# A change to a kernel

A Trainium2 kernel in raw Bass. Each change is traced through the code before it is run; then its result is given, and at the end why.

## The inputs

From the reference program:

~~~python
D_MODEL = 2048
BATCH = 1
SEQ = 256
DEPTH = 1
EPS = 1e-6
NSA_HEAD_DIM = 128
NSA_HEADS = D_MODEL // 256
NSA_KV_GROUPS = 2
NSA_HPG = NSA_HEADS // NSA_KV_GROUPS
NSA_WIDTH = NSA_HEADS * NSA_HEAD_DIM
NSA_KV_WIDTH = NSA_KV_GROUPS * NSA_HEAD_DIM
CMP_BLOCK = 32
CMP_STRIDE = 16
SLC_BLOCK = 64
SLC_TOPK = 16
WINDOW = 512
Q_BLOCK = 128
SEL_BIG = 1e6
RWKV_HEAD_DIM = 64
RWKV_HEADS = D_MODEL // 128
RWKV_WIDTH = RWKV_HEADS * RWKV_HEAD_DIM
W_RANK = 64
A_RANK = 64
G_RANK = 160
LNX_EPS = 64e-5
NSA_COLS = NSA_WIDTH + 6 * NSA_KV_WIDTH + 3 * NSA_HEADS
RWKV_COLS = 3 * RWKV_WIDTH + W_RANK + A_RANK + G_RANK
IN_COLS = NSA_COLS + RWKV_COLS
MIX_WIDTH = NSA_WIDTH + RWKV_WIDTH
MEM_TOKENS = 256
MEM_HEADS = 4
MEM_HEAD_DIM = D_MODEL // MEM_HEADS
N_GROUPS = 4
EXPERTS_PER_GROUP = 8
N_EXPERTS = N_GROUPS * EXPERTS_PER_GROUP
TOP_K_INNER = 2
EXPERT_FF = 256
kernel_name = "hymba_nsa_rwkv7_hiermoe_layer"
~~~

The reference program's inputs, by name, type and shape:

~~~text
x: float32 [1, 256, 2048]
mem: float32 [1, 256, 2048]
ln1_g: float32 [1, 2048]
w_in: float32 [1, 2048, 5944]
cmp_pos_k: float32 [1, 32, 128]
cmp_w1_k: float32 [1, 4096, 128]
cmp_w2_k: float32 [1, 128, 128]
cmp_pos_v: float32 [1, 32, 128]
cmp_w1_v: float32 [1, 4096, 128]
cmp_w2_v: float32 [1, 128, 128]
nsa_norm_g: float32 [1, 1024]
rwkv_mu: float32 [1, 3360]
rwkv_w0: float32 [1, 1024]
rwkv_w_up: float32 [1, 64, 1024]
rwkv_a0: float32 [1, 1024]
rwkv_a_up: float32 [1, 64, 1024]
rwkv_g_up: float32 [1, 160, 1024]
rwkv_k_k: float32 [1, 1024]
rwkv_k_a: float32 [1, 1024]
rwkv_r_k: float32 [1, 16, 64]
rwkv_lnx_g: float32 [1, 1024]
rwkv_lnx_b: float32 [1, 1024]
w_out: float32 [1, 2048, 2048]
ln_mem_g: float32 [1, 2048]
ln2_g: float32 [1, 2048]
wq_mem: float32 [1, 2048, 2048]
wk_mem: float32 [1, 2048, 2048]
wv_mem: float32 [1, 2048, 2048]
wo_mem: float32 [1, 2048, 2048]
ln3_g: float32 [1, 2048]
router_group_w: float32 [1, 2048, 4]
router_group_b: float32 [1, 4]
router_expert_w: float32 [1, 2048, 32]
router_expert_b: float32 [1, 32]
moe_w_gate: float32 [1, 32, 2048, 256]
moe_w_up: float32 [1, 32, 2048, 256]
moe_w_down: float32 [1, 32, 256, 2048]
lnf_g: float32 [2048]
~~~

## The kernel

This version passes the check below. Parts that the changes do not touch are left out, as marked.

~~~python
from contextlib import ExitStack
import concourse.bass as bass
from concourse import mybir
F32 = mybir.dt.float32
F32R = mybir.dt.float32r
I32 = mybir.dt.int32
ALU = mybir.AluOpType
ACT = mybir.ActivationFunctionType
AX = mybir.AxisListType
P = 128
T, D = 256, 2048
NT = T // P
NC = D // P
# ... lines 14 to 25 left out
RW = 1024
# ... lines 27 to 32 left out
UC = 256
# ... lines 34 to 38 left out
class Progress:
    def __init__(self, sem, steps):
        self.sem, self.steps, self.n = sem, list(steps), 0
        self.value = {k: i + 1 for i, k in enumerate(self.steps)}
# ... lines 43 to 49 left out
def decoder_layer(nc, x_in, mem, ln1_g, w_in, cmp_pos_k, cmp_w1_k, cmp_w2_k, cmp_pos_v, cmp_w1_v,
# ... lines 51 to 55 left out
    with ctx:
        def sem(name):
            return ctx.enter_context(nc.semaphore(name))
# ... lines 59 to 63 left out
        def over(name, at, *dims, dtype=F32R):
            return nc.alloc_sbuf_tensor_at(name, [P, *dims], dtype, offset=arena_base + 4 * at)
# ... lines 66 to 83 left out
        UN = NC * UC
        fixed = Region(0, FIXED)
        ring = fixed.take(RING, UN)
        hT_at = fixed.at
        hT = fixed.take(NC, T)
        concat_at = fixed.at
# ... lines 90 to 103 left out
        x_slot = over("tokens", start, NT, D, dtype=F32)
# ... lines 105 to 127 left out
        first_square_junk = over("first_square_junk", -(-r1.at // 8) * 8, NT, D, dtype=mybir.dt.bfloat16)
# ... lines 129 to 144 left out
        blk = over("compress_blocks", piece_at[-1], 2, CMP, 32, dtype=F32)
        r1.at = piece_at[4] + 2 * PW
# ... lines 147 to 149 left out
        zer = over("zeros", r1.at, P)[:, :]
        r1.take(P)
        diag_at = r1.at
        dg = over("norm_diagonals", diag_at, NT, P, dtype=F32)
# ... lines 154 to 171 left out
        w1_home = (kmT.rearrange("p c t -> p (c t)"), over("compress_v_weights", sm_at, UN, dtype=F32)[:, :])
# ... lines 173 to 177 left out
        hid_hi = (over("hidden_hi_low_chunks", concat_at, 8, T), over("hidden_hi_high_chunks", HI, 8, T))
        hid_lo = over("hidden_lo_chunks", hT_at, NC, T)
        pieces = [over(f"piece{i}", at, 2, PW) for i, at in enumerate(piece_at)]
        mem_square_junk = over("mem_square_junk", sm_at + UN, D, dtype=mybir.dt.bfloat16)[:, :]
        r3 = Region(keep2, ARENA)
        rwkv_hi = over("rwkv_outputs_hi", start, NC // 2, T)
        square_junk = over("square_junk", start + NC // 2 * T, NT, D, dtype=mybir.dt.bfloat16)
# ... lines 185 to 192 left out
        qmT = over("memory_queries", start, NC, T, dtype=F32)
# ... lines 194 to 196 left out
        units_at = (keep2 - UN, 0, UN, 2 * UN, 3 * UN, concat_at, ARENA - UN, hT_at)
        expert_unit = [over(f"expert_unit{i}", at, UN, dtype=F32)[:, :] for i, at in enumerate(units_at)]
        h3 = over("h3_by_chunk", start, NC, 2, NT, P)
        hs = over("entries_by_expert", start, NC, 2 * T, dtype=F32)
        r5 = Region(x_end, ARENA - UN)
        lnp, rb = r5.take(NC), r5.take(36)
        hs_pair = over("pair_entries", -(-r5.at // 8) * 8, NC, P, dtype=F32)
        rw, iota_e, not_before = r5.take(NC, 36), r5.take(2 * T), r5.take(P)
        ones, minus, lgT = r5.take(P), r5.take(P), r5.take(T)
        by_tile, upto, lg = r5.take(2, NE), r5.take(2, NE), r5.take(2, 36)
        rtmp, both_sums = r5.take(2, NE), r5.take(36)
        first_entry, last_entry, entry_sum = r5.take(2), r5.take(2), r5.take(2)
        r5.take(-(-(x_end + NC + 36) // 8) * 8 + NC * P - r5.at)
        r5.at = -(-r5.at // 8) * 8
        def take_over(name, *dims):
            v = over(name, r5.at, *dims)
            r5.take(*dims)
            return v
        late_square_junk = over("late_square_junk", entries_end, 2, NT, 512, dtype=mybir.dt.bfloat16)
        osp = [take_over(f"down_hi_lo_{i}", 2, 512) for i in range(2)]
        hid = r5.take(FF)
        thm = r5.take(FF)
        tTs = over("hidden_turned", entries_end + 2 * NT * P, 2, 2, P, dtype=F32)
        G = over("slot_onehots", r5.at, NT, 4 * CAP, dtype=F32)
        r5.take(NT, 4 * CAP)
        Gt = over("scatter_onehots", entries_end, 2, NT, P)
        G_all = over("entry_onehots", entries_end, NT, 2 * T)
        slot_weight, half_factor, factor2 = r5.take(2), r5.take(2), r5.take(2)
        round_weights, round_pos = r5.take(NT, 3), r5.take(NT, 2)
        assert r3.at <= ARENA - 2 * UN
        def gate_up_unit(i):
            return expert_unit[i].rearrange("p (g c n) -> p g c n", g=2, n=FF)
        def down_unit(i):
            return expert_unit[i].rearrange("p (c n) -> p c n", n=D)
        def unit_of(p, kind, e):
            if p >= NPAIR - 2 and kind == 2 or p == NPAIR - 1 and kind == 1:
                return 6 * NPAIR - (6 if kind == 1 else 4 if p < NPAIR - 1 else 2) + e
            if kind == 2:
                return 6 * p + 6 + e
            return 6 * p - (2 if p else 0) + (4 if p and kind else 2 * kind) + e
        assert sorted(unit_of(p, k, e) for p in range(NPAIR) for k in range(3) for e in range(2)) == list(range(6 * NPAIR))
        lspl = [over(f"loop_split{i}", at, 2, HU) for i, at in
                enumerate((2 * UN, 3 * UN, ARENA - 2 * UN, ARENA - UN))]
        over_hT, over_concat = over("act_over_hT", hT_at, NC, T), over("act_over_concat", concat_at, NC, T)
        lnf = expert_unit[unit_of(NPAIR - 1, 0, 0) % NSLOT][:, 0:D]
        final_junk = over("final_square_junk", units_at[unit_of(NPAIR - 1, 0, 0) % NSLOT] + D, 8, 512,
                          dtype=mybir.dt.bfloat16)
        iota_r = r5.take(CAP)
        entry, late_entry = r5.take(2, NE), r5.take(2, NE)
        edge, base = r5.take(NE), r5.take(NE)
        gd_, ge, geq, goh = (r5.take(2, NGR) for _ in range(4))
        rmax, rtop, pg, m2, e2, w1_, w2_ = (r5.take(2) for _ in range(7))
        d8, eq8, o1, o2, c8 = (r5.take(2, EPG) for _ in range(5))
        comb = r5.take(2, NPAIR, 3)
        routed, posm = r5.take(2, NE), r5.take(2, NE)
        wtie = r5.take(EPG)
        osum = r5.take(2)
        ioti = small_i[:, 0:P]
        base_i = small_i[:, P // 2:P // 2 + NE]
        count_i = ctx.enter_context(nc.sbuf_tensor("visit_counts", [P, 4], I32))
        def slot(s):
            return ring[:, s, :]
        def unit_kc(s):
            return slot(s).rearrange("p (c n) -> p c n", n=UC)
        c_ln1, c_lnm, c_ln2, c_nsa, c_w0, c_a0, c_kk, c_ka, c_rk, c_lg, c_lb = (
            0, 16, 32, 48, 56, 64, 72, 80, 88, 96, 104)
        c_ln3 = 112
        c_mu, c_posk, c_posv = 128, 156, 188
        def col(i):
            return prm[:, i:i + 1]
        bank = [ctx.enter_context(nc.psum_tensor(f"bank{i}", [P, 512], F32)) for i in range(8)]
        def b2(i, n=2):
            return bank[i][:, :].rearrange("p (a b) -> p a b", a=n)
        win = w_in[0].rearrange("(c p) n -> p c n", p=P)
        R0 = NSA_COLS
        units = []
        def wcols(w, c0):
            return w[:, :, c0:c0 + UC]
        units.append(("misc", win, R0 + 3 * RW))
        units.append(("misc2", win, None))
        def rkv(g):
            for j in range(3):
                units.append((("rkv", g, j), win, R0 + j * RW + g * UC))
# ... lines 280 to 295 left out
        for w, i in mem_units:
            units.append(((w, i), wkm if w == "mk" else wvm, i * UC))
# ... lines 298 to 302 left out
        index = {k: n for n, k in enumerate(keys)}
        LOOPS = (("wout", w_out[0]), ("wq", wq_mem[0]), ("wo", wo_mem[0]))
        NLU = D // UC
# ... lines 306 to 356 left out
            k for g in range(NGRP) for k in
            [("X0", g, 0), ("AM", g, 1, 0), ("X0", g, 1), ("AM", g, 1, 1)]
            + [("AM", g, lv) for lv in LV if lv > 1]])
        SUMMED = {"na": 16, "n2": 24, "n3": 32, "nf": 40}
        squared = sem("act_squared")
        NORMS = ("n1", "nm", "na", "n2", "n3")
        fills = {k: (4 if k == "na" else 8) for k in NORMS}
        act_n = Progress(sem("act_norm"), [k for n in NORMS + ("nf",) for k in ([("n1", q, tt) for tt in range(NT) for q in ("sq", "sqrt")]
                                               if n == "n1" else ([] if n in SUMMED else [(n, "sq")]) + [(n, "sqrt")])])
        dve_n = Progress(sem("dve_norm"), [k for n in NORMS for k in
                                           ([("n3", "out", 0), ("n3", "out", 1), ("n3", "var"), ("n3", "out", 2),
                                             ("n3", "out", 3), ("n3", "factor")] + [("n3", "out", f) for f in range(4, 8)]
                                            if n == "n3" else
                                            [(n, "var"), (n, "factor" if n == "n2" else "diag")] * (n != "n1")
                                            + [("n1", k, tt) for tt in range(NT) for k in ("var", "diag")] * (n == "n1")
                                            + [(n, "out", f) for f in range(fills[n]) if n == "n1"])]
                         + [("nf", "var")] + [("nf", "out", f) for f in range(8)])
        act_h1 = Progress(sem("tokens_hi"), range(8))
        act_mh = Progress(sem("mem_hi"), range(8))
        dve_ml = Progress(sem("mem_lo"), range(8))
        pe_n = Progress(sem("pe_norm"), [(n, f) for n in NORMS for f in range(fills[n])])
        HT = [(h, tt) for h in range(NH) for tt in range(NT)]
        NHT = len(HT)
        pe_a = Progress(sem("pe_nsa"), ["h", "sum", "kv"] + [
            k for i in range(NHT + 2) for k in
            ([("s", i)] if i < NHT else []) + ([("t", i - 1)] if 0 < i <= NHT else [])
            + ([("o", i - 2)] if i > 1 else [])])
        dve_a = Progress(sem("dve_nsa"), ["cube", "gelu", "kcmp"] + [
            k for i in range(NHT) for k in (("m", i), ("p", i))])
        act_a = Progress(sem("act_nsa"), ["hcw", "hc", "th"] + [
            k for i in range(NHT + 2) for k in
            ([("e", i)] if i < NHT else []) + ([("t", i - 1)] if 0 < i <= NHT else [])
            + ([("o", i - 2)] if i > 1 else [])])
        pool_a = Progress(sem("pool_nsa"), ["blk"])
        pe_loop = sem("pe_loop")
        loop_full = [sem(f"loop_raw_full{i}") for i in range(2)]
# ... lines 393 to 398 stand in the diff
        def loop_source(wv_, n, i, s):
            if n == 1:
                return wv_[:, :, bass.ds((2 * i + s) * UC, UC)]
            k = NC // 2 * (s ^ (n == 0))
            return wv_[:, k:k + NC // 2, bass.ds((2 * i) * UC, WC)]
        def loop_slot(n, s):
            return unit_kc(s) if n == 1 else slot(s).rearrange("p (c n) -> p c n", n=WC)
        MEM_ORDER = [("s", 0), ("s", 1), ("t", 0), ("s", 2), ("o", 0), ("t", 1), ("s", 3), ("o", 1),
                     ("t", 2), ("t", 3), ("o", 2), ("o", 3)]
        pe_m = Progress(sem("pe_mem"), [k for w, h in MEM_ORDER
                                        for k in ([(w, h, 0), (w, h, 1)] if w == "s" else [(w, h)])])
        dve_m = Progress(sem("dve_mem"), [k for h in range(MH) for k in
                                          [("m", h, 0), ("m", h, 1), ("p", h, 0), ("p", h, 1)]])
        act_m = Progress(sem("act_mem"), [k for w, h in MEM_ORDER
                                          for k in ([("e", h, 0), ("e", h, 1)] if w == "s" else [(w, h)])])
        def score_bank(h, tt):
            return bank[2 - 2 * (h % 2) + tt]
        def turned_bank(h):
            return bank[4 + 3 * (h % 2)]
        def output_banks(h):
            return (2, 3) if h % 2 else (5, 6)
        pe_r = Progress(sem("pe_router"), ["flat", "logits", "pos", "cnt"])
        dve_r = Progress(sem("dve_router"), ["h3lo", "flat", "gd", "goh", "m2", "routed", "all", "base", "posm", "ovi", "weights"])
        act_r = Progress(sem("act_router"), [("h3hi", i) for i in range(NLU // 2)] + ["flat", "ge", "e2"])
        unit_full = [sem(f"expert_unit{i}_full") for i in range(NSLOT)]
        pe_gu, pe_dq = sem("moe_gate_up_half"), sem("moe_down_quarter")
        last_down = [[sem(f"last_down{k}_quarter{q}_full") for q in range(4)] for k in range(2)]
        onehot_g = sem("moe_slot_onehot")
        pe_hs, act_hs, dve_hs = sem("moe_gathered"), sem("moe_gathered_odd"), sem("moe_gathered_even")
        act_pair, dve_pair, pool_pair = sem("moe_first_pair_odd"), sem("moe_first_pair_even"), sem("moe_pair_copied")
        pe_gt, dve_gt = sem("moe_slots_known"), sem("moe_slots_copied")
        act_th, dve_h1, dve_hid = sem("moe_tanh"), sem("moe_hidden_1"), sem("moe_hidden")
        pe_trh, act_tT = sem("moe_hidden_transposed"), sem("moe_hidden_copied")
        act_os, dve_os = sem("moe_down_hi"), sem("moe_down_lo")
        pe_sc, dve_sc = sem("moe_scattered"), sem("moe_added")
        over_full, over_done = sem("round_weights_full"), sem("round_pair_done")
# ... lines 435 to 439 left out
        SRC_NA, SRC_N2, SRC_MEM = 1, 5, 13
# ... lines 441 to 468 left out
        def piece_half(p, part):
# ... lines 470 to 472 left out
            return piece_buffer(p)[:, part, :].rearrange("p (c n) -> p c n", n=UC if keys[n][0] in TOKMAJOR else P)
# ... lines 474 to 495 left out
        def _(sp):
            def load(n):
                key, src, c0 = units[n]
                if n >= 2:
                    sp.wait_ge(piece_lo, 4 * (n - 2) + 4)
                if key == "misc2":
                    sp.dma_start(raw_unit(n)[:, :, 32:56], win[:, :, 2560:2584]).then_inc(s_gates, 16)
                    src, dst = win[:, :, R0 + 3 * RW + 256:R0 + 3 * RW + 288], raw_unit(n)[:, :, 0:32]
                else:
                    src, dst = wcols(src, c0), raw_unit(n)
                sp.dma_start(dst, src).then_inc(raw_full[n % 2], 16)
# ... lines 507 to 512 left out
            for w, r, n in rows:
                src = (rwkv_r_k[0].rearrange("(a b) d -> a (b d)", b=2) if w is None
                       else w[0].rearrange("(a b) -> a b", b=P))
                sp.dma_start(tA[r:r + n, 0, 0:P], src).then_inc(s_prm, 16)
# ... lines 517 to 543 left out
            for i, (w) in enumerate((cmp_w1_k, cmp_w1_v)):
                sp.dma_start(w1_home[i].rearrange("p (l f) -> p l f", l=CMP),
                             w[0].rearrange("(l d) f -> d l f", d=HD)).then_inc(s_w1[i], 16)
            for i, w in enumerate((cmp_w2_k, cmp_w2_v)):
# ... lines 548 to 550 left out
            def load_unit(expert, kind, i, full):
                if kind < 2:
                    for gu, src in enumerate((moe_w_gate, moe_w_up)):
                        w = src[0, bass.ds(expert, 1)].rearrange("e (p c) n -> p (e c) n", p=P)
                        sp.dma_start(gate_up_unit(i)[:, gu], w[:, kind * (NC // 2):kind * (NC // 2) + NC // 2, :])\
                            .then_inc(full, 16)
                else:
                    w = moe_w_down[0, bass.ds(expert, 1)].rearrange("e (c p) n -> p (e c) n", p=P)
# ... lines 559 to 563 left out
            for n, (_, w) in enumerate(LOOPS):
# ... lines 565 to 651 left out
        def _(pe):
            PASSES = ((0, 0), (0, 1), (1, 0))
            def hidden_x(part, c):
                return hid_lo[:, c] if part else hid_hi[c // 8][:, c % 8]
            def product(k):
# ... lines 657 to 668 left out
                if key == "misc2":
# ... lines 670 to 672 left out
                    for t, (x_, w_) in enumerate(PASSES):
                        mm = pe.matmul(b[0:56, 0:T], w(w_)[:, c % 4, :], hidden_x(x_, c),
# ... lines 675 to 678 left out
                if key[0] in TOKMAJOR:
                    if r == 0:
                        pe.matmul(b2(n % 2, 4), zer, bc(zer.unsqueeze(1), 4, P), start=True, stop=False)
                    half = k % 8 // 4
                    c = 4 * (p % 4) + k % 4
                    for x_, w_ in PASSES:
                        mm = pe.matmul(b[:, half * UC:half * UC + UC], hidden_x(x_, c)[:, half * P:half * P + P],
                                       w(w_)[:, k % 4, :], start=False, stop=r == 2 * NC - 1 and x_ == 1)
                else:
                    half, c = divmod(r, NC)
                    for t, (x_, w_) in enumerate(PASSES):
                        mm = pe.matmul(b[:, half * T:half * T + T], w(w_)[:, k % 8, :], hidden_x(x_, c),
# ... lines 691 to 699 left out
            def norm_transpose(name, f, src, by, free, place=part):
# ... lines 701 to 703 left out
                for j in range(4):
                    c = 4 * c4 + j
                    mm = pe.matmul(bank[4 + f % 4][:, j * P:j * P + P], src[:, tt, c * P:c * P + P], by[:, tt, :],
                                   start=True, stop=True)
                mm.then_inc(*pe_n.mark((name, f)))
            def token_transpose(name, f, added, free):
                tt, c4 = part(f)
                pe.wait_ge(out_loop, added + f + 3)
# ... lines 712 to 735 left out
            def head_sums(b, src):
                for pi in range(2):
                    for tt in range(NT):
                        at = 2 * (NT * pi + tt)
                        mm = pe.matmul(bank[b][:, at:at + 2], src[:, pi, tt * P:tt * P + P], heads2, start=True, stop=True)
                return mm
            def head_spread(b, src):
                for pi in range(2):
                    for tt in range(NT):
                        o = slice(tt * P, tt * P + P)
                        mm = pe.transpose(b2(b)[:, pi, o], src[:, pi, o], ident)
                return mm
            for g in range(NGRP):
# ... lines 749 to 774 left out
                for tt in range(NT):
                    for k, c, pi in pairs(tt):
                        for r in HEADS:
                            pe.matmul(b2(2 + 2 * tt, 4)[r, k, :].rearrange("p (a b) -> p a b", a=2),
# ... lines 779 to 785 left out
                for tt in range(NT):
                    for k, c, pi in pairs(tt):
                        for r in HEADS:
                            mm = pe.matmul(b2(3 + 3 * tt, 4)[r, k, :].rearrange("p (a b) -> p a b", a=2),
# ... lines 790 to 792 left out
                for lv in LV:
# ... lines 794 to 799 left out
                    for k in range(8):
                        for r in HEADS:
                            mm = pe.matmul(b2(2, 8)[r, k, :], AM[r, k // 4, k % 4, :], X[r, 0, k // 4, k % 4, :],
# ... lines 803 to 808 left out
                    if lv < 5:
                        for k in range(8):
                            for r in HEADS:
                                mm = pe.matmul(b2(5, 8)[r, k, :], X[r, 1, k // 4, k % 4, :], Ps[r, k // 4, k % 4, :],
                                               start=True, stop=True)
                        mm.then_inc(*pe_rw.mark(("X", g, lv, 0)))
                    for k in range(8):
                        for r in HEADS:
                            mm = pe.matmul(b2(7, 8)[r, k, :], Ps[r, k // 4, k % 4, :], X[r, 1, k // 4, k % 4, :],
# ... lines 818 to 988 left out
                if 0 < i <= NHT:
                    nsa_transposes(i - 1)
                    gap2()
                if i > 1:
                    nsa_values(i - 2)
                    gap2()
            gap2()
            pe.wait_ge(*dve_n.at(("na", "diag")))
            for f in range(4):
                norm_transpose("na", f, ya, dg, None)
            pe.wait_ge(*act_proj.at(keys[-1]))
            pe.nop().then_inc(out_loop, 2)
            def looped_tokens(n, src, src_ready, turn=0):
                for q in range(PAIRS):
                    pe.wait_ge(out_loop, n * NLU + max(2, 2 * q))
                    for s in range(2):
                        for h in range(2):
                            pe.wait_ge(loop_lo, 4 * q + 2 * (NLU * n + s) + h + 1)
                            pe.wait_ge(src_lo, src_ready[s])
                            for half in range(2):
                                b = bank[2 * (q % 2) + half][:, :]
                                for c in range(NC // 4):
                                    cc = NC // 2 * (s ^ turn) + NC // 4 * h + c
                                    for k, (x_, y_) in enumerate(PASSES):
                                        end = s + h == 2 and c == NC // 4 - 1 and k == 2
                                        mm = pe.matmul(b, src(x_, cc)[:, half * P:half * P + P],
                                                       lspl[2 * s + h][:, y_, c * WC:c * WC + WC],
                                                       start=s + h + c + k == 0, stop=end)
                                if s + h == 2 and half == 0:
                                    mm.then_inc(pe_first, 1)
                        mm.then_inc(pe_loop, 1)
            def looped_turned(n, src, src_ready):
                with pe.Fori(0, NLU // 2) as i:
                    for s in range(2):
                        pe.wait_ge(out_loop, n * NLU + s + 1 + 2 * i)
                        for h in range(2):
# ... lines 1025 to 1036 stand in the diff
                    return over_concat[:, c, :]
# ... lines 1038 to 1047 stand in the diff
                for tt in range(NT):
                    if h >= 2:
                        pe.wait_ge(*act_m.at(("e", h - 2, tt)))
                    for j in range(4):
                        mm = pe.matmul(score_bank(h, tt)[:, 0:T], qmT[:, 4 * h + j, tt * P:tt * P + P],
                                       kmT[:, 4 * h + j, :], start=j == 0, stop=j == 3)
                    mm.then_inc(*pe_m.mark(("s", h, tt)))
            def memory_transposes(h):
                pe.wait_ge(*dve_m.at(("p", h, 1)))
                if h >= 2:
                    pe.wait_ge(*act_m.at(("t", h - 2)))
                for mt in range(2):
                    for tt in range(NT):
                        mm = pe.transpose(turned_bank(h)[:, mt * T + tt * P:mt * T + tt * P + P],
                                          mp[:, h % 2, tt, mt * P:mt * P + P], ident)
                mm.then_inc(*pe_m.mark(("t", h)))
            def memory_values(h):
                pe.wait_ge(*act_m.at(("t", h)))
                if h == 1:
                    for tt in range(NT):
                        pe.wait_ge(*act_m.at(("e", 2, tt)))
                elif h >= 2:
                    pe.wait_ge(src_lo, SRC_MEM + h - 1)
                for j in range(4):
                    for mt in range(2):
                        mm = pe.matmul(bank[output_banks(h)[j // 2]][:, (j % 2) * T:(j % 2) * T + T],
                                       vm[:, mt, (4 * h + j) * P:(4 * h + j) * P + P], mpT[:, h % 2, mt, :],
                                       start=mt == 0, stop=mt == 1)
                mm.then_inc(*pe_m.mark(("o", h)))
            for what, h in MEM_ORDER:
                if what == "s":
                    memory_scores(h)
                elif what == "t":
                    memory_transposes(h)
                else:
                    memory_values(h)
            looped_tokens(2, normed, (SRC_MEM + MH // 2, SRC_MEM + MH))
# ... lines 1085 to 1116 left out
            for src, at in ((routed, 0), (upto, 64)):
                for tt in range(NT):
                    mm = pe.matmul(bank[0][:, at:at + NE], ones, src[:, tt, :], start=tt == 0, stop=tt == 1)
# ... lines 1120 to 1152 left out
            def gate_up(p, q):
                half = q // 2
                def place(e):
                    return unit_of(p, half, e) % NSLOT
                if q % 2 == 0:
                    for e in range(2):
                        pe.wait_ge(unit_full[place(e)], 32 * (unit_of(p, half, e) // NSLOT + 1))
# ... lines 1160 to 1162 left out
                elif q % 2 == 0:
                    pe.wait_ge(pool_pair, 2 * p + half - 1)
# ... lines 1165 to 1209 left out
            def scattered(b, f, q, turn):
                for half in range(2):
                    mm = pe.matmul(bank[b][:, :], Gt[:, turn, f % 2, :], osp[q % 2][:, half, :],
                                   start=half == 0, stop=half == 1)
# ... lines 1214 to 1292 left out
        def _(act):
# ... lines 1294 to 1298 left out
            def sumsq(name, src, n, junk):
                for tt in range(NT):
                    ins = A(junk, src[:, tt, 0:n], ACT.Square, accum_out=rms_s[:, tt:tt + 1])
# ... lines 1302 to 1305 left out
            def copy_out(n):
# ... lines 1307 to 1309 left out
                if key == "misc":
                    ins = nc.scalar.copy(zraw[:, 0:2, 1:T + 1], b2(i))
# ... lines 1312 to 1314 left out
                elif key[0] == "rkv":
                    act.wait_ge(*(dve_rw.at(("mix", key[1] - 1)) if key[1] else dve_c.at("mixm")))
                    ins = nc.scalar.copy(zraw[:, 2 * key[2]:2 * key[2] + 2, 1:T + 1], b2(i))
                else:
# ... lines 1319 to 1321 left out
                    elif key[0] == "mv":
                        dst = vm[:, :, j * UC:j * UC + UC]
# ... lines 1324 to 1327 left out
                    ins = nc.scalar.copy(dst, b2(i))
# ... lines 1329 to 1383 left out
            for g in range(NGRP):
# ... lines 1385 to 1389 left out
                for pi in range(2):
                    cw, ca = 2 * g + pi, 8 + 2 * g + pi
                    A(tA[:, pi, :], b2(2)[:, pi, :], ACT.Tanh, bias=prm2[:, cw:cw + 1], scale=0.5)
                    ins = A(tB[:, pi, :], b2(3)[:, pi, :], ACT.Tanh, bias=prm2[:, ca:ca + 1], scale=0.5)
# ... lines 1394 to 1475 left out
            for i in range(NHT + 2):
# ... lines 1477 to 1492 left out
                if 0 < i <= NHT:
# ... lines 1494 to 1497 left out
                        act.wait_ge(*pe_a.at(("o", i - 3)))
                    t_ = pT[:, (i - 1) % 2]
                    nc.scalar.copy(flat(t_[:, 0:4]).rearrange("p (a b) -> p a b", a=2)[:, :, 0:nk], b2(5)[:, :, 0:nk])
                    nc.scalar.copy(t_[0:NCMP, 4, :], bank[6][0:NCMP, 0:P]).then_inc(*act_a.mark(("t", i - 1)))
                    if i == NHT:
                        rwkv_outputs_hi(1).then_inc(src_hi, 1)
                    gap2()
                if i > 1:
                    h, tt = HT[i - 2]
                    act.wait_ge(*pe_a.at(("o", i - 2)))
                    nc.scalar.copy(ya[:, tt, h * P:h * P + P], bank[7][:, 0:P]).then_inc(*act_a.mark(("o", i - 2)))
                    act.wait_ge(*act_a.at(("o", i - 2)))
                    if i > 2:
                        act.wait_ge(squared, i - 2)
                    A(junk, ya[:, tt, h * P:h * P + P], ACT.Square, accum_out=rms_p[:, tt, h:h + 1])\
                        .then_inc(squared, 1)
                    gap2()
            def loop_half(s, h):
                nc.scalar.copy(lspl[2 * s + h][:, 0, :], slot(s)[:, h * HU:h * HU + HU]).then_inc(loop_hi, 1)
            def loop_weights(at, s):
                act.wait_ge(loop_full[s], 8 * at + 16)
                for h in range(2):
                    loop_half(s, h)
            def squares(i, n):
                for tt in range(NT):
                    act.wait_ge(out_loop, n * NLU + tt + 3 + 2 * i)
                    if n and i >= 2:
                        act.wait_ge(squared, SUMMED["n2"] + NT * (i - 2) + tt + 1)
                    A(late_square_junk[:, i % 2, tt, :] if n else square_junk[:, tt, bass.ds(i * WC, WC)], x[:, tt, bass.ds(i * WC, WC)], ACT.Square,
                      accum_out=rms_p[:, tt, bass.ds(i, 1)]).then_inc(squared, 1)
            def loop_stream(n, out_copy=False, last=False, square_last=True):
                def step(i, s, weights):
                    if out_copy or weights:
                        act.wait_ge(pe_loop, 2 * i + n * NLU + s + 1)
                    if out_copy:
# ... lines 1533 to 1539 stand in the diff
                        squares(i, n)
                if last:
                    for i in range(PAIRS):
                        for s in range(2):
                            step(i, s, i < PAIRS - 1)
                        if i < PAIRS - 1:
                            tokens_hi(i)
                    return
                with act.Fori(0, NLU // 2 - 1) as i:
                    for s in range(2):
                        step(i, s, True)
                step(NLU // 2 - 1, 0, not last)
                step(NLU // 2 - 1, 1, False)
            def tokens_hi(i):
                for tt in range(NT):
                    ins = A(h3_part(0, tt, i), x_part(tt, i), ACT.Copy)
                ins.then_inc(*act_r.mark(("h3hi", i)))
            act.wait_ge(loop_full[0], 16)
            act.wait_ge(piece_read, PIECES - 2)
            loop_half(0, 0)
            root("na")
            gap2()
            for f in range(4):
                normed_hi("na", f, c_nsa, lambda c: over_hT[:, c, :]).then_inc(src_hi, 1)
            loop_half(0, 1)
            loop_weights(0, 1)
            loop_stream(0, square_last=False)
            for f in range(8):
                normed_hi("n2", f, c_ln2, lambda c: over_concat[:, c, :]).then_inc(src_hi, 1)
                if f == 5:
                    squares(NLU // 2 - 1, 0)
            loop_weights(NLU, 1)
            root("n2")
            loop_stream(1, out_copy=True)
            act.wait_ge(*dve_n.at(("n2", "factor")))
            for what, h in MEM_ORDER:
# ... lines 1576 to 1587 left out
                else:
                    act.wait_ge(*pe_m.at(("o", h)))
                    for j in range(2):
                        ins = nc.scalar.copy(over_concat[:, 4 * h + 2 * j:4 * h + 2 * j + 2, :], b2(output_banks(h)[j]))
# ... lines 1592 to 1609 left out
            def gathered(q, first):
# ... lines 1611 to 1615 left out
                for e in range(2):
                    ins = nc.scalar.copy(hs_pair[:, o, e * CAP:e * CAP + CAP], hs[:, o, bass.ds(first[e], CAP)])
# ... lines 1618 to 1620 left out
            def hidden(b):
                return nc.scalar.copy(tTs[:, b, :, :], b2(b, 4)[:, 0:2, :])
# ... lines 1623 to 1688 left out
        def _(dve):
# ... lines 1690 to 1709 left out
            def normed_out(name, f, gcol):
                tt, c4 = part(f)
                dve.wait_ge(*pe_n.at((name, f)))
                g_ = prm[:, gcol + 4 * c4:gcol + 4 * c4 + 4].unsqueeze(2)
                V.tensor_tensor(hT[:, 4 * c4:4 * c4 + 4, tt * P:tt * P + P], b2(4 + f % 4, 4), bc(g_, 4, P), ALU.mult)\
# ... lines 1715 to 1776 left out
            V.tensor_scalar(gates, b2(3, 16)[:, 0:2, 0:24], 0.5, 0.5, ALU.mult, ALU.add).then_inc(*dve_c.mark("gates"))
            dve.wait_ge(*pool_c.at("masks"))
            for g in range(NGRP):
# ... lines 1780 to 1797 left out
                V.tensor_copy(by_head(tI), bc(small_k.unsqueeze(2), 8, CH)).then_inc(*dve_rw.mark(("kn", g)))
# ... lines 1799 to 1811 left out
                V.tensor_tensor(tF, tF, b2(5), ALU.mult)
# ... lines 1813 to 1831 left out
                V.tensor_tensor(tI, b2(6), zv, ALU.mult).then_inc(*dve_rw.mark(("tI", g)))
                m2_ = bc(flat(M2).unsqueeze(1), 4, P)
                def masked(dst, b):
                    return V.tensor_tensor(dst.rearrange("p a b c -> p a (b c)"), b2(b, 4), m2_, ALU.mult)
                for tt in range(NT):
                    dve.wait_ge(*pe_rw.at(("G", g, tt)))
                    masked(AB[:, tt], 2 + 2 * tt)
                    link(V.tensor_tensor(X[:, 0, tt], b2(5 + 2 * tt, 8)[:, 0:4, :], bc(M0.unsqueeze(1), 4, CH), ALU.mult))
                    V.tensor_tensor(X[:, 0, tt], X[:, 0, tt], bc(id64.unsqueeze(1), 4, CH), ALU.add)\
# ... lines 1841 to 1885 left out
                V.tensor_copy(by_head(tC), bc(small_v.unsqueeze(2), 8, CH)).then_inc(*dve_rw.mark(("vn", g)))
                dve.wait_ge(*pe_rw.at(("vb", g)))
                link(V.tensor_tensor(tB, tB, b2(4), ALU.mult))
# ... lines 1889 to 1893 left out
                V.tensor_tensor(concatT[:, 8 + 2 * g:10 + 2 * g, :], tB, b2(5), ALU.mult)\
# ... lines 1895 to 1927 left out
            for i in range(NHT + 2):
                if i < NHT:
# ... lines 1930 to 1936 left out
                    V.tensor_tensor(s2, b2(2 + i % 2)[:, :, 0:nk], bc(biasw[:, tt, 0:nk].unsqueeze(1), 2, nk), ALU.add)
# ... lines 1938 to 1955 left out
                    V.tensor_tensor(p2, p2, bc(c_[:, 1:3].unsqueeze(2), 2, nk), ALU.mult)\
                        .then_inc(*dve_a.mark(("p", i)))
                if 0 < i <= NHT:
                    gap2()
                    if i == NHT:
                        dve.wait_ge(src_hi, 1)
                        V.tensor_tensor(over_concat[:, NC // 2:, :], concatT[:, NC // 2:, :], rwkv_hi[:, :, :].bitcast(F32),
                                        ALU.subtract).then_inc(src_lo, 1)
                if i > 1:
                    gap2()
            gap2()
            for p in range(issued2[0], PIECES):
                piece_rest(p)
            def loop_half(at, s, h):
                dve.wait_ge(loop_hi, 2 * at + 2 * s + h + 1)
                sl, r = lspl[2 * s + h], h * HU
                V.tensor_tensor(sl[:, 1, :], slot(s)[:, r:r + HU], sl[:, 0, :].bitcast(F32), ALU.subtract)\
                    .then_inc(loop_lo, 1)
            def loop_weights(at, s):
                for h in range(2):
                    loop_half(at, s, h)
            everything = slice(None)
            diagonals("na", NH * HD)
            loop_half(0, 0, 0)
            for f in range(4):
                dve.wait_ge(src_hi, SRC_NA + f + 1)
                normed_lo(f, c_nsa, lambda c: over_concat[:, c, :], lambda c: over_hT[:, c, :]).then_inc(src_lo, 1)
            loop_half(0, 0, 1)
            loop_weights(0, 1)
            def tokens_lo(i):
                dve.wait_ge(*act_r.at(("h3hi", i)))
                for tt in range(NT):
                    ins = V.tensor_tensor(h3_part(1, tt, i), x_part(tt, i), h3_part(0, tt, i).bitcast(F32), ALU.subtract)
                return ins
            def loop_stream(n, residual=True, last=False):
                def step(i, s, weights):
                    if residual and s == 1:
                        for tt in range(NT):
                            if tt == 0:
                                dve.wait_ge(pe_first, i + PAIRS * (n // 2) + 1)
                            else:
# ... lines 1997 to 2002 stand in the diff
                    for i in range(PAIRS):
                        for s in range(2):
                            if last and s and i:
                                tokens_lo(i - 1)
                            step(i, s, i < PAIRS - 1 or (s == 0 and not last))
                    return
                with dve.Fori(0, NLU // 2 - 1) as i:
                    for s in range(2):
                        step(i, s, True)
                step(NLU // 2 - 1, 0, not last)
                step(NLU // 2 - 1, 1, False)
            dve.wait_ge(s_x, 16)
            loop_stream(0)
            for f in range(8):
                dve.wait_ge(src_hi, SRC_N2 + f + 1)
                normed_lo(f, c_ln2, lambda c: over_hT[:, c, :], lambda c: over_concat[:, c, :]).then_inc(src_lo, 1)
            rms_var("n2", D)
            loop_weights(NLU, 1)
            link(rms_factor("n2"))
            V.tensor_scalar(query_minus, rms_r, -MHD ** -0.5, None, ALU.mult)
            V.tensor_scalar(query_factor, rms_r, MHD ** -0.5, None, ALU.mult).then_inc(*dve_n.mark(("n2", "factor")))
            dve.wait_ge(*dve_n.at(("n2", "factor")))
            loop_stream(1, residual=False)
            def output_lo(h):
                dve.wait_ge(*act_m.at(("o", h)))
                for j in range(2):
                    o = (everything, slice(4 * h + 2 * j, 4 * h + 2 * j + 2), everything)
                    ins = V.tensor_tensor(over_hT[o], b2(output_banks(h)[j]), over_concat[o].bitcast(F32), ALU.subtract)
                ins.then_inc(src_lo, 1)
            for h in range(MH):
                st = mst[:, h % 2]
                for tt in range(NT):
                    dve.wait_ge(*pe_m.at(("s", h, tt)))
                    if h >= 2:
                        dve.wait_ge(*act_m.at(("e", h - 2, tt)))
# ... lines 2038 to 2068 left out
            def first_only(dst, eq, w):
                n = w.shape[-1]
                link(TT(dst, eq, bc(w.unsqueeze(1), 2, n), ALU.mult))
                link(V.tensor_reduce(rtop, dst, AX.X, ALU.max))
                link(TT(dst, dst, bc(rtop.unsqueeze(2), 2, n), ALU.is_equal))
# ... lines 2074 to 2078 left out
            TT(gd_, lg[:, :, 0:NGR], bc(rmax.unsqueeze(2), 2, NGR), ALU.subtract).then_inc(*dve_r.mark("gd"))
            dve.wait_ge(*dve_r.at("gd"))
            link(V.tensor_scalar(geq, gd_, 0.0, None, ALU.is_equal))
            link(TT(goh, geq, bc(wtie[:, 0:NGR].unsqueeze(1), 2, NGR), ALU.mult))
            link(V.tensor_reduce(rtop, goh, AX.X, ALU.max))
            TT(goh, goh, bc(rtop.unsqueeze(2), 2, NGR), ALU.is_equal).then_inc(*dve_r.mark("goh"))
# ... lines 2085 to 2087 left out
            link(TT(tmp, lge, bc(goh.unsqueeze(2), 2, EPG, NGR), ALU.mult))
            link(V.tensor_reduce(d8, tmp, AX.X, ALU.add))
            link(V.tensor_reduce(rmax, d8, AX.X, ALU.max))
            link(TT(d8, d8, bc(rmax.unsqueeze(2), 2, EPG), ALU.subtract))
# ... lines 2092 to 2096 left out
            link(TT(eq8, d8, bc(m2.unsqueeze(2), 2, EPG), ALU.is_equal))
            first_only(o2, eq8, wtie)
            link(TT(eq8, o1, o2, ALU.add))
            for t in range(NT):
                ins = TT(routed[:, t].rearrange("p (g j) -> p g j", g=NGR), bc(goh[:, t].unsqueeze(2), NGR, EPG),
                         bc(eq8[:, t].unsqueeze(1), NGR, EPG), ALU.mult)
# ... lines 2103 to 2120 left out
            def slot_numbers():
                link(TT(late_entry, entry, bc(edge.unsqueeze(1), 2, NE), ALU.is_gt))
                link(TT(posm, entry, bc(base.unsqueeze(1), 2, NE), ALU.subtract))
# ... lines 2124 to 2133 left out
            def expert_weights():
# ... lines 2135 to 2145 left out
                link(TT(c8, o1, bc(w1_.unsqueeze(2), 2, EPG), ALU.mult))
                link(TT(eq8, o2, bc(w2_.unsqueeze(2), 2, EPG), ALU.mult))
                link(TT(c8, c8, eq8, ALU.add))
                V.tensor_copy(comb[:, :, :, 0], bc(rms_r.unsqueeze(2), 2, NPAIR))
                for t in range(NT):
                    for e in range(2):
                        ins = TT(comb[:, t, :, 1 + e].rearrange("p (g j) -> p g j", g=NGR), bc(goh[:, t].unsqueeze(2), NGR, EPG // 2),
                                 bc(c8[:, t].rearrange("p (j e) -> p e j", e=2)[:, e].unsqueeze(1), NGR, EPG // 2), ALU.mult)
                ins.then_inc(*dve_r.mark("weights"))
            def pair_copied(o, first):
                for e in range(2):
                    ins = V.tensor_copy(hs_pair[:, o, e * CAP:e * CAP + CAP], hs[:, o, bass.ds(first[e], CAP)])
# ... lines 2158 to 2227 left out
            with dve.If(nov > 0):
                dve.wait_ge(squared, SUMMED["nf"] - 4)
                V.tensor_copy(osum[:, 0:1], osum[:, 1:2]).then_inc(over_done, 1)
                with dve.Fori(0, ROUNDS - 1) as r:
# ... lines 2232 to 2236 left out
                    TT(late_entry, entry, bc(edge.unsqueeze(1), 2, NE), ALU.is_gt).then_inc(over_base, 1)
                    dve.wait_ge(over_base, r * 5 + 3)
                    TT(posm, entry, bc(base.unsqueeze(1), 2, NE), ALU.subtract).then_inc(over_base, 1)
                    dve.wait_ge(over_base, r * 5 + 4)
                    TT(posm, posm, late_entry, ALU.mult).then_inc(over_base, 1)
                    with dve.Fori(0, NPAIR) as j:
# ... lines 2243 to 2245 left out
                        V.tensor_copy(round_weights, comb[:, :, bass.ds(j, 1), :].rearrange("p t o c -> p t (o c)"))
                        V.tensor_copy(round_pos, posm[:, :, bass.ds(j * 2, 2)]).then_inc(over_g, 1)
                        dve.wait_ge(over_g, v * 2 + 1)
                        for tt in range(NT):
                            ins = TT(G[:, tt, 0:P].rearrange("p (e s) -> p e s", s=CAP), bc(iota_r.unsqueeze(1), 2, CAP),
                                     bc(round_pos[:, tt, :].unsqueeze(2), 2, CAP), ALU.is_equal)
                        ins.then_inc(over_g, 1)
                        pair_copied(slice(0, NC), [dve.value_load(base_i[0:1, bass.ds(j * 2 + e, 1)], min_val=0,
# ... lines 2254 to 2278 left out
        def _(pool):
# ... lines 2280 to 2292 left out
            for k, B in enumerate((2, 4, 8, 16, 32, 64)):
# ... lines 2294 to 2325 left out
            for g in range(NGRP):
                def level(lv, t0, t1):
                    n = 4 * (t1 - t0)
                    a = AB[:, t0:t1].rearrange("p a b c d -> p (a b) c d")[:, :, 0, :]
                    return G_.tensor_tensor(AM[:, t0:t1].rearrange("p a b c -> p (a b) c"), a,
                                            bc(MTk[:, lv, :].unsqueeze(1), n, CH), ALU.mult)
                for tt in range(NT):
                    pool.wait_ge(*dve_rw.at(("G", g, tt)))
                    link(G_.tensor_tensor(X[:, 1, tt], AB[:, tt, :, 0, :], bc(MTk[:, 0, :].unsqueeze(1), 4, CH), ALU.mult))
                    G_.tensor_tensor(X[:, 1, tt], X[:, 1, tt], bc(id64.unsqueeze(1), 4, CH), ALU.add)\
# ... lines 2336 to 2342 left out
            for i in range(2):
                G_.memset(blk[:, i, :, 2 * NCMP:], 0.0)
                for n in range(NG):
                    kv = kvc[:, 2 * i + n, :].rearrange("p (m r) -> p m r", r=STRIDE)
                    for lh in range(2):
                        o = blk[:, i, lh * 16:lh * 16 + 16, n * NCMP:n * NCMP + NCMP].rearrange("p l c -> p c l")
                        c0 = (c_posk, c_posv)[i] + lh * 16
                        ins = G_.tensor_tensor(o, kv[:, lh:lh + NCMP, :],
                                               bc(prm[:, c0:c0 + 16].unsqueeze(1), NCMP, 16), ALU.add)
# ... lines 2352 to 2377 left out
            def copied_pair(p):
                first = [pool.value_load(base_i[0:1, 2 * p + e:2 * p + e + 1], min_val=0, max_val=2 * T - CAP)
                         for e in range(2)]
                for half in range(2):
                    pool.wait_ge(pe_gu, 2 * p + half - 1)
                    o = slice(NC // 2 * half, NC // 2 * half + NC // 2)
                    for e in range(2):
                        ins = G_.tensor_copy(hs_pair[:, o, e * CAP:e * CAP + CAP], hs[:, o, bass.ds(first[e], CAP)])
# ... lines 2386 to 2407 left out
def kernel(**inputs):
# ... lines 2409 to 2418 left out
    for i, (shape, dtype) in enumerate(_OUTS):
# ... lines 2420 to 2425 left out
~~~

## The check

Each version is built for the chip and then run in the instruction-level simulator with its race detector on. The run must end, and the outputs must be finite and agree with the reference within bounds. A version can fail by a data race, a semaphore race, a deadlock, NaN or inf, wrong values, a read of memory that it has not written, or a refusal by the build. The simulator fills memory that was never written with NaN and refuses most reads of bytes that still belong to an earlier tile.

## Change 1, to the kernel above

~~~diff
--- before.py
+++ after.py
@@ -393,6 +393,7 @@
         loop_hi, loop_lo = sem("loop_hi"), sem("loop_lo")
         src_hi, src_lo = sem("loop_activations_hi"), sem("loop_activations_lo")
         out_loop = sem("loop_copied")
+        query_low = sem("query_low_copied")
         pe_first = sem("pe_loop_first_tile")
         PAIRS = NLU // 2
         WC = 2 * UC
@@ -1025,12 +1026,13 @@
                             pe.wait_ge(loop_lo, 4 * i + 2 * (NLU * n + s) + h + 1)
                             pe.wait_ge(src_lo, src_ready[h])
                             for half in range(2):
-                                b = bank[2 * s + half][:, 0:UC]
+                                b = bank[2 * s + half]
                                 for c in range(NC // 2):
-                                    for k, (x_, y_) in enumerate(PASSES):
-                                        at = c * UC + half * P
-                                        mm = pe.matmul(b, lspl[2 * s + h][:, y_, at:at + P], src(x_, NC // 2 * h + c),
-                                                       start=h + c + k == 0, stop=h == 1 and c == NC // 2 - 1 and k == 2)
+                                    cc, at = NC // 2 * h + c, c * UC + half * P
+                                    pe.matmul(b2(2 * s + half), lspl[2 * s + h][:, 0, at:at + P], src[:, :, cc, :],
+                                              start=h + c == 0, stop=False)
+                                    mm = pe.matmul(b[:, UC:2 * UC], lspl[2 * s + h][:, 1, at:at + P], src[:, 1, cc, :],
+                                                   start=False, stop=h == 1 and c == NC // 2 - 1)
                         mm.then_inc(pe_loop, 1)
             def mixed(x_, c):
                 if x_:
@@ -1038,10 +1040,11 @@
                 return over_hT[:, c, :] if c < NC // 2 else rwkv_hi[:, c - NC // 2, :]
             def normed(x_, c):
                 return (over_concat, over_hT)[x_][:, c, :]
+            both = over("normed_lo_hi", hT_at, 2, NC, T)
             looped_tokens(0, mixed, (SRC_NA, SRC_N2), turn=1)
             for f in range(8):
                 token_transpose("n2", f, 0, lambda i: (src_lo, SRC_N2 + i + 1))
-            looped_turned(1, normed, (SRC_N2 + 4, SRC_MEM))
+            looped_turned(1, both, (SRC_N2 + 4, SRC_MEM))
             def memory_scores(h):
                 if h == 0:
                     pe.wait_ge(out_loop, 2 + 2 * NLU)
@@ -1533,7 +1536,7 @@
                         for half in range(2):
                             ins = nc.scalar.copy(qmT[:, bass.ds(4 * i + 2 * s + half, 1), :],
                                                  bank[2 * s + half][:, 0:UC].unsqueeze(1))
-                        ins.then_inc(out_loop, 1)
+                        ins.then_inc(query_low, 1)
                     if weights:
                         loop_weights(2 * i + n * NLU + 2, s)
                     if not out_copy and s == 1 and (weights or square_last):
@@ -1997,6 +2000,12 @@
                                 dve.wait_ge(pe_loop, 2 * i + n * NLU + 2)
                             xs = x[:, tt, bass.ds(i * WC, WC)]
                             V.tensor_tensor(xs, xs, bank[2 * (i % 2) + tt][:, :], ALU.add).then_inc(out_loop, 1)
+                    if not residual:
+                        dve.wait_ge(query_low, 2 * i + s + 1)
+                        for half in range(2):
+                            o = qmT[:, bass.ds(4 * i + 2 * s + half, 1), :]
+                            ins = V.tensor_tensor(o, o, bank[2 * s + half][:, UC:2 * UC].unsqueeze(1), ALU.add)
+                        ins.then_inc(out_loop, 1)
                     if weights:
                         loop_weights(2 * i + n * NLU + 2, s)
                 if residual:
~~~

### Trace

1. The hunks, in order.
- Hunk 1 adds the semaphore `query_low`.
- Hunk 2 replaces three passes into `bank[2*s+half][:, 0:UC]` by two matmuls: hi weights against `src[:, :, cc, :]` into the whole bank, lo weights against `src[:, 1, cc, :]` into columns 256:512.
- Hunk 3 declares `both`, shape [P, 2, NC, T] at `hT_at`, and passes it as `src`.
- Hunk 4 makes the ScalarE copy to `qmT` increment `query_low` instead of `out_loop`.
- Hunk 5 makes VectorE, for n = 1, wait on `query_low`, add columns 256:512 into `qmT` and increment `out_loop`.

2. Does `both` cover the right bytes? `hT_at = fixed.at`, `hT = fixed.take(NC, T)`, `concat_at = fixed.at` put `concat_at` at `hT_at + 4096` elements. So `both[:, 0]` lies on `over_hT` and `both[:, 1]` on `over_concat`. For n2, ScalarE writes hi into `over_concat` (`normed_hi("n2", f, c_ln2, lambda c: over_concat[:, c, :])`). VectorE writes lo into `over_hT` (`normed_lo(f, c_ln2, lambda c: over_hT[:, c, :], ...)`). Index 0 is lo and index 1 is hi, which agrees with `normed`.

3. Who writes under the name `normed_lo_hi`? No instruction does; the bytes are written as `act_over_hT` and `act_over_concat`. Both names are raw aliases made by `alloc_sbuf_tensor_at`, not pool tiles. All 16 chunks of both parts are written by the eight f steps. Whether the simulator treats such an alias as another tile's bytes, the Trainium skill does not say. The ordering lines `pe.wait_ge(src_lo, src_ready[h])`, with values 9 and 13, are unchanged, and each lo step waits `src_hi >= SRC_N2 + f + 1`, so hi is complete too. The bytes read for a given `cc` are those the old passes read. This remains a risk and not a shown fault.

4. Operand legality. The moving operand has dims [128][2, step 4096][256, step 1]. A row of `both` is 8192 elements, so 4096 is an element step inside the partition and far below 32768. The output `b2(2*s+half)` is [128, 2, 256] fp32, 2 KiB, exactly one bank, and 512 moving columns is the limit. Both operands are F32R as before. The VectorE add takes one PSUM input, [128, 1, 256], and one SBUF input of the same shape in F32, in place. No new SBUF space is taken, since `both` is an overlay. The semaphore total cannot be formed from the printed lines.

5. Accumulation. The Trainium skill, page "PSUM — Partial Sum Buffer", states that a first matmul clears the written-bits of the whole bank and sets those of the columns it writes. At h = 0, c = 0 the first matmul has `start=True` and writes all 512 columns. The second, `start=False`, finds the bits of 256:512 set and adds. Over cc = 0..15, columns 0:256 sum Whi·xlo and columns 256:512 sum Whi·xhi + Wlo·xhi. The old `PASSES` (0,0), (0,1), (1,0) gave xhi·Whi, xhi·Wlo and xlo·Whi, the same three terms. `stop=True` falls only on the last matmul, into 256:512; the same page says the last flag acts like no flag on the chip. `mm` is that last matmul, and matmuls complete in program order, so `mm.then_inc(pe_loop, 1)` covers both banks of s.

6. Semaphore counts, with NLU = 8, n = 1. TensorE waits `out_loop >= 9 + s + 2*i`. Before loop 1 `out_loop` stands at 2 + 8 = 10.
- i = 0: waits 9 and 10, both met. ScalarE waits `pe_loop` 9, copies, and `query_low` becomes 1. VectorE waits 1, adds, and `out_loop` becomes 11. For s = 1: `pe_loop` 10, `query_low` 2, `out_loop` 12.
- i = 1: TensorE waits 11 for banks 0, 1 and 12 for banks 2, 3, which are the VectorE adds of trip 0 on those banks.
- i = 3: waits 15 and 16; `query_low` reaches 7, 8; `out_loop` ends at 18, matching `pe.wait_ge(out_loop, 2 + 2 * NLU)` in `memory_scores`.
VectorE runs `Fori(0, 3)` and then `step(3, 0)` and `step(3, 1)`, eight increments as ScalarE gave before. All increments of `out_loop` after the nop now come from VectorE, and all of `query_low` from ScalarE, each in queue order.

7. Bank conflicts and `qmT` order. The cited page forbids two engines on one bank and quadrant, reads included. ScalarE reads banks 2s and 2s+1; the increment sits on the second copy of its FIFO queue, and VectorE reads those banks only after `dve.wait_ge(query_low, 2 * i + s + 1)`. That wait also orders the ScalarE write of chunks 4i+2s+half before the in-place add. Meanwhile ScalarE and TensorE work on the other pair of banks. The next ScalarE read of the same banks waits on `pe_loop`, behind the TensorE wait on `out_loop`. The two adds write different chunks, and the neighbouring `loop_weights` touches only `lspl` and the ring.

8. Can the new wait close a cycle? VectorE step (i, s) waits `query_low`, then `loop_hi`. ScalarE step (i, s) increments `query_low` first, then `loop_hi`, so the order agrees. TensorE (i, s) needs `loop_lo >= 4i + 16 + 2s + h + 1`, given by VectorE step (i−1, s), or before the loop for i = 0 (`step(i, s, ... s == 0 and not last)` of loop 0 and `loop_weights(NLU, 1)`). Of TensorE's steps, VectorE step (i−1, s) needs only (i−1, s). Every edge from TensorE to VectorE points to an earlier trip or to before the loop; inside a trip VectorE waits for ScalarE and ScalarE for TensorE.

9. Did anything lean on `out_loop` coming from ScalarE? `memory_scores(0)` writes `score_bank(0, tt)`, banks 2 and 3, after 18, now the last VectorE read of them, itself behind the ScalarE copy. Banks 0 and 1 for h = 1 are covered by count 17. The overwrite of `over_concat` and `over_hT` in the memory phase follows `pe_m ("o", h)`, later matmuls than all reads of `both`. The SP waits in the `LOOPS` block, lines 565 to 651, are left out; the values of `out_loop` keep their meaning of bank released.

10. Do columns 256:512 of banks 0 to 3, newly written, hold live data? Loop 0 used full banks 0 to 3, read by the residual adds. TensorE has already waited `out_loop >= f + 3` up to 10 in `token_transpose` at f = 7, so those reads are finished. The norm transposes use banks 4 to 7.

11. Weighing. No race, cycle or arithmetic fault follows from the printed lines. The riskiest new access is the TensorE read of `both`, an alias never written under its own name; it is closed by `concat_at = fixed.at` for the address and `pe.wait_ge(src_lo, src_ready[h])` for the order. Next come the partial `stop` flag and the VectorE bank read, closed by the `query_low` wait. The version is expected to pass.

Verdict before the run: it passes the check (chance of passing: 77 in 100).

### Result

The version read memory that it had not written, or went out of bounds.

~~~text
RuntimeError: Attempt to read data for sbuf tensor normed_lo_hi_7135 (id: 54) accessed memory that's potentially conflicting with
  - act_over_hT_90 (line 65, 
~~~

## Trying a fix

The message refuses a read through `normed_lo_hi` of bytes held by `act_over_hT`; line 65 belongs to the latter's entry, where the message is cut. `normed_lo` and `normed_hi` of n2 write through `over_hT` and `over_concat`, while the first matmul of `looped_turned` reads the same bytes through `both`, the alias that hunk 3 adds. Step 3 raised this but dismissed it as not shown. Waits of 9 and 13 on `src_lo` give order, not ownership. The second matmul's `src[:, 1, cc, :]` has the same slip against `act_over_concat`. Writers and readers need one allocation. Declaring it where `over_hT` and `over_concat` are made, and slicing both from it, mends both parts and keeps the wide matmul.

~~~diff
--- before.py
+++ after.py
@@ -238,5 +238,6 @@
         lspl = [over(f"loop_split{i}", at, 2, HU) for i, at in
                 enumerate((2 * UN, 3 * UN, ARENA - 2 * UN, ARENA - UN))]
-        over_hT, over_concat = over("act_over_hT", hT_at, NC, T), over("act_over_concat", concat_at, NC, T)
+        normed_lo_hi = over("normed_lo_hi", hT_at, 2, NC, T)
+        over_hT, over_concat = normed_lo_hi[:, 0], normed_lo_hi[:, 1]
         lnf = expert_unit[unit_of(NPAIR - 1, 0, 0) % NSLOT][:, 0:D]
         final_junk = over("final_square_junk", units_at[unit_of(NPAIR - 1, 0, 0) % NSLOT] + D, 8, 512,
@@ -1041,9 +1042,8 @@
             def normed(x_, c):
                 return (over_concat, over_hT)[x_][:, c, :]
-            both = over("normed_lo_hi", hT_at, 2, NC, T)
             looped_tokens(0, mixed, (SRC_NA, SRC_N2), turn=1)
             for f in range(8):
                 token_transpose("n2", f, 0, lambda i: (src_lo, SRC_N2 + i + 1))
-            looped_turned(1, both, (SRC_N2 + 4, SRC_MEM))
+            looped_turned(1, normed_lo_hi, (SRC_N2 + 4, SRC_MEM))
             def memory_scores(h):
                 if h == 0:
~~~

All writes and reads of these bytes now go through one tensor, at the same addresses and with the same counts, and no space is added. Two risks remain. At h = 0 only chunks 0 to 7 are likely ready, so a check that took the whole span between the lo and hi blocks would still object. A left-out line might also need a tensor where a slice now stands. Exact patterns and the existing slicing style make a pass likely. Chance of passing: 80 in 100.

The patched version passed the check.

The run confirms that one tensor for writer and reader removes the refusal, and the check found no second fault behind it; it was not run on a chip. Addresses, waits and instructions are those of the failing version, so the patch only quiets the check, and gives up nothing of the change. The forecast's "All writes and reads of these bytes now go through one tensor" is too wide: `hid_lo` also lies at `hT_at`. It holds for the n2 parts.

## Why change 1 failed

The rule comes from the check's description and the message: most reads are refused when their bytes still belong to another tensor, and raw `alloc_sbuf_tensor_at` overlays count. Before the change, `normed` read these bytes through the two tensors that wrote them.

By the code only the checker objects: `both[:, 1]` starts 16 × 256 = 4096 elements after `hT_at`, at `concat_at`, and the `src_lo` waits order these reads as they ordered the old ones. No run on a chip is shown.

The trace in hindsight. Step 3 reached the place and noted, correctly, that the names are raw aliases and not pool tiles. It left open whether the simulator's ownership rule binds them, and wrongly ended with "This remains a risk and not a shown fault". The check's description already said that most reads of bytes belonging to an earlier tile are refused. The printed code pointed the same way: `normed` reads `over_hT` and `over_concat`, the very tensors that `normed_hi` and `normed_lo` write.

Step 11 called the read "closed by `concat_at = fixed.at`" and the `src_lo` wait. Those lines settle address and order, not ownership.

The counts of step 6 hold on recount (`out_loop` 10 to 18, `query_low` up to 8). The two lesser risks of step 11, the partial `stop` flag and the VectorE bank read, stand unchanged in the patched version, which passed.

To carry over. When a change reads SBUF bytes through a new overlay made with `over(...)`, check that those bytes were last written through that same tensor or a slice of it; a correct address and a correct wait do not satisfy the simulator's ownership check.
